# A change to a kernel

A Trainium2 kernel in raw Bass. Each change is traced through the code before it is run; then its result is given, and at the end why.

## The inputs

From the reference program:

~~~python
D_MODEL = 1024
BATCH = 1
SEQ = 256
DEPTH = 1
HEAD_DIM = 64
DIL_GROUPS = ((128, 1), (512, 4), (2048, 16))
DIL_HEADS_PER_GROUP = 4
DIL_HEADS = DIL_HEADS_PER_GROUP * len(DIL_GROUPS)
DIL_OUT = DIL_HEADS_PER_GROUP * HEAD_DIM
SB_HEADS = 8
SB_OUT = SB_HEADS * HEAD_DIM
ROPE_THETA = 500000.0
ROPE_DIMS = HEAD_DIM // 4
Q_BLOCK = 128
N_EXPERTS = 32
TOP_K = 4
D_EXPERT = D_MODEL
SWIGLU_ALPHA = 1.702
SWIGLU_LIMIT = 7.0
MOE_BLOCK = 256
NORM_EPS = 1e-6
NEG_INF = -1e30
IN_COLS = 3 * DIL_HEADS * HEAD_DIM + 3 * SB_HEADS * HEAD_DIM + 2 * D_MODEL
kernel_name = "hybrid_dilated_stickbreaking_moe_layer"
_drawn_inputs = setup_inputs
def setup_inputs(seed: int = 0) -> dict:
    key = jax.random.key(seed)
    ks = jax.random.split(key, 24)
    def normal(k, shape, scale):
        return jax.random.normal(k, shape, jnp.float32) * scale
    L, D, E, F = DEPTH, D_MODEL, N_EXPERTS, D_EXPERT
    positions = (jnp.arange(SEQ, dtype=jnp.int32)[None, :]
                 + jax.random.randint(ks[2], (BATCH, 1), 0, 4096, dtype=jnp.int32))
    return {
        "x": normal(ks[0], (BATCH, SEQ, D), 1.0),
        "c": normal(ks[1], (BATCH, D), 1.0),
        "positions": positions,
        "ada_w": normal(ks[3], (L, D, 6 * D), D ** -0.5),
        "ada_b": normal(ks[4], (L, 6 * D), 0.01),
        "norm_mix_pre": 1.0 + normal(ks[5], (L, D), 0.05),
        "norm_mix_post": 1.0 + normal(ks[6], (L, D), 0.05),
        "norm_ffn_pre": 1.0 + normal(ks[7], (L, D), 0.05),
        "norm_ffn_post": 1.0 + normal(ks[8], (L, D), 0.05),
        "w_in": normal(ks[9], (L, D, IN_COLS), D ** -0.5),
        "w_branch_a": normal(ks[10], (L, DIL_OUT, D), DIL_OUT ** -0.5),
        "w_branch_b": normal(ks[11], (L, SB_OUT, D), SB_OUT ** -0.5),
        "w_out": normal(ks[12], (L, D, D), D ** -0.5),
        "w_router": normal(ks[13], (L, D, E), D ** -0.5),
        "b_router": normal(ks[14], (L, E), 0.01),
        "w_up": normal(ks[15], (L, E, D, 2 * F), D ** -0.5),
        "b_up": normal(ks[16], (L, E, 2 * F), 0.01),
        "w_down": normal(ks[17], (L, E, F, D), F ** -0.5),
        "b_down": normal(ks[18], (L, E, D), 0.01),
    }
def setup_inputs(seed=0):
    import zlib
    import numpy as np
    out = dict(_drawn_inputs(seed))
    spreads = {}
    factors = {'b_up': 8.0, 'b_down': 8.0}
    for name, (base, spread) in spreads.items():
        noise = np.random.default_rng([zlib.crc32(name.encode()), seed]).standard_normal(out[name].shape)
        drawn = base * np.exp(spread * noise) if base else spread * noise
        out[name] = __import__('jax').numpy.asarray(drawn.astype(out[name].dtype))
    for name, factor in factors.items():
        out[name] = (out[name] * factor).astype(out[name].dtype)
    return out
~~~

## The kernel

This version passes the check below. Parts that the changes do not touch are left out, as marked.

~~~python
from contextlib import ExitStack
import numpy as np
import concourse.bass as bass
from concourse import mybir
ALU = mybir.AluOpType
ACT = mybir.ActivationFunctionType
F32 = mybir.dt.float32
I32 = mybir.dt.int32
AX_X = mybir.AxisListType.X
ds = bass.ds
P = 128
D = 1024
KT = D // P
T = 256
TT = T // P
HD = 64
NG, SLOTS = 3, 4
DIL_W = NG * SLOTS * HD
SB_H = 8
SB_W = SB_H * HD
QA, KA, VA = 0, DIL_W, 2 * DIL_W
QB = 3 * DIL_W
KB, VB = QB + SB_W, QB + 2 * SB_W
GA = QB + 3 * SB_W
GB = GA + D
HALF = 8
E = 32
# ... lines 28 to 34 left out
CW = 512
RING = 6
# ... lines 37 to 50 left out
        bank = 4
        for p, (G, _) in enumerate(PASSES[k]):
# ... lines 53 to 59 left out
def down_tiles(k, p):
    G = PASSES[k][p][0]
# ... lines 62 to 69 left out
C_ID = 0
# ... lines 71 to 73 left out
C_FIRST = C_FREQ + HALF
C_ONE, C_LE, C_GE, C_ST, C_NG, C_IOTA = (C_FIRST + i * P for i in range(6))
# ... lines 76 to 79 left out
C_W = C_STACK + E
R_ADAB, R_G = 0, 48
R_C = R_G + 4 * KT
R_N = R_C + KT
# ... lines 84 to 94 left out
    for tt in range(TT):
# ... lines 96 to 115 left out
    def add(self, name, bank):
        self.place[name] = (bank, self.count[bank])
        self.count[bank] += 1
    def bank(self, name):
        return self.place[name][0]
    def wait_free(self, eng, name):
        b, n = self.place[name]
        if not isinstance(n, int) or n > 0:
            eng.wait_ge(self.free[b], n)
    def wait_full(self, eng, name):
        b, n = self.place[name]
        eng.wait_ge(self.full[b], n + 1)
    def wait_read(self, eng, name):
        b, n = self.place[name]
        eng.wait_ge(self.free[b], n + 1)
def layer_kernel(nc, a, out):
    ctx = ExitStack()
    with ctx:
        def sb(name, width, dt=F32, rows=P):
            return ctx.enter_context(nc.sbuf_tensor(name, [rows, width], dt))
        def sem(name):
            return ctx.enter_context(nc.semaphore(name))
        ring = sb("ring", RING * KT * CW)
        cst = sb("cst", C_W)
        x_res = sb("x_res", TT * D)
        hT = sb("hT", KT * T)
# ... lines 142 to 144 left out
        grow = sb("grow", D)
# ... lines 146 to 149 left out
        cols = sb("cols", R_N)
        mod = sb("mod", 48)
        small = sb("small", 96)
# ... lines 153 to 159 left out
        ident = cst[:, C_ID:C_ID + P]
        ones = cst[:, C_ONE:C_ONE + P]
# ... lines 162 to 164 left out
        def slot(g):
            s = g % RING
            return ring[:, s * KT * CW:(s + 1) * KT * CW]
        def chunk(g, width=CW, kt=KT):
            return slot(g)[:, 0:kt * width].rearrange("p (k n) -> p k n", k=kt)
        x3 = x_res[:, :].rearrange("p (t d) -> p t d", t=TT)
        xn3 = xn[:, :].rearrange("p (t d) -> p t d", t=TT)
        hT3 = hT[:, :].rearrange("p (k t) -> p k t", k=KT)
        def region(at, shape):
            n = int(np.prod(shape))
            v = arena[:, at:at + n]
            if len(shape) == 2:
                v = v.rearrange("p (x y) -> p x y", x=shape[0])
            elif len(shape) == 3:
                v = v.rearrange("p (x y z) -> p x y z", x=shape[0], y=shape[1])
            return v
        qk = region(0, (TT, 2 * DIL_W))
        vtok = region(3072, (TT, DIL_W + SB_W))
        qkT = region(5632, (12, T))
        sbT = region(8704, (8, T))
        gates = region(10752, (16, T))
# ... lines 186 to 193 stand in the diff
        hidT = region(6144, (2, F))
        Y = hid
        S = region(10240, (TT, T))
        Sg = region(10752, (2, TT * P))
        GT = region(11264, (2, T))
        GTg = {4: hT[:, 0:4 * T].rearrange("p (g t) -> p g t", g=4),
               2: hT[:, 4 * T:6 * T].rearrange("p (g t) -> p g t", g=2)}
        xw = region(11776, (8, T))
        pick = yaT[:, :].rearrange("p (c m) -> p c m", c=4)
        lg = region(13824, (8, TT * E))
        posm = region(14336, (TT, E + 1))
        gate = region(14336 + 2 * (E + 1), (TT, E + 1))
        top = region(14336 + 4 * (E + 1), (TT, 8))
        posm2 = region(14336 + 4 * (E + 1) + 16, (TT, E + 1))
# ... lines 208 to 218 stand in the diff
        bank_free = [sem(f"bank_free{b}") for b in range(8)]
        slot_full = [sem(f"slot_full{s}") for s in range(RING)]
        ld_cst, ld_rows, ld_x, ld_pos, ld_small = map(sem, (
            "ld_cst", "ld_rows", "ld_x", "ld_pos", "ld_small"))
        xn_ready, ec_ready, silu_ready, ang_ready, rope_ready = map(sem, (
            "xn_ready", "ec_ready", "silu_ready", "ang_ready", "rope_ready"))
        rot_done, pick_ready, sb_na, sb_e, sb_ln = map(sem, (
# ... lines 226 to 233 stand in the diff
            "cls_ready", "s_ready", "g_ready", "sg_ready"))
        m_ready, act_ready, acc_done, out_ready, stored = map(sem, (
            "m_ready", "act_ready", "acc_done", "out_ready", "stored"))
        rms_ready, sq_ready = map(sem, (
            "rms_ready", "sq_ready"))
# ... lines 239 to 244 stand in the diff
        xe_full, xe_read = sem("xe_full"), sem("xe_read")
        chain = sem("chain")
        front = []
        where = {}
        def add_chunk(name, src, kt=KT, width=CW):
            where[name] = len(front)
            front.append((src.rearrange("(k p) n -> p k n", p=P), kt, width))
        ada = a["ada_w"][0]
# ... lines 253 to 271 stand in the diff
        for q in range(4):
            un.add(f"hT{q}", q)
        for m in range(4):
            un.add(f"ar{m}", 4 + m % 2)
        un.add("ada_a", 7)
        rot = []
        for n in ("sbq0", "sbq1", "sbk0", "sbk1", "sbv0", "sbv1", "qk00", "qk01", "qk10", "qk11", "qk20", "qk21",
                  "va00", "va01", "va1", "qkT0", "qkT1", "qkT2", "qkT3", "qkT4", "qkT5"):
# ... lines 280 to 286 left out
        for i in range(SLOTS):
# ... lines 288 to 290 left out
            for g in range(NG):
                un.add(f"pT{i}{g}", 5 + g)
            un.add(f"g{2 * i + 1}", 0)
            if i % 2:
# ... lines 295 to 313 stand in the diff
            un.add(n, b)
        un.add("gateT", 2)
        un.add("rank", 1)
        un.add("grow2a", 4)
        un.add("grow2b", 5)
# ... lines 319 to 330 stand in the diff
        def down_weights(kk):
            return slot(NF + 4 + kk // 4)[:, kk % 4 * D:(kk % 4 + 1) * D]
        def by_class(eng, cls, body, tag, root):
            only = [eng.engine]
# ... lines 335 to 367 left out
        block = ctx.enter_context(nc.Block())
        @block.sync
        def _(sp):
            rows = small_rows
            for r, name, count in ((R_C, "c", KT), (R_ADAB, "ada_b", 48), (R_G, "norm_mix_pre", KT),
                                   (R_G + KT, "norm_mix_post", KT), (R_G + 2 * KT, "norm_ffn_pre", KT),
                                   (R_G + 3 * KT, "norm_ffn_post", KT)):
                sp.dma_start(rows[r:r + count, :], a[name][0].rearrange("(k p) -> k p", p=P)).then_inc(ld_rows, 16)
            sp.dma_start(cst[:, 0:C_FIRST], a["cst"][:, 0:C_FIRST]).then_inc(ld_cst, 16)
            sp.dma_start(x3, a["x"][0].rearrange("(t p) d -> p t d", p=P)).then_inc(ld_x, 16)
            for g, (src, kt, width) in enumerate(front):
                if g >= RING:
                    sp.wait_ge(*released[names[g - RING]])
                sp.dma_start(chunk(g, width, kt), src).then_inc(slot_full[g % RING], 16)
            def up_load(e, kk):
                src = a["w_up"][0][ds(e, 1), kk * P:(kk + 1) * P, :]
                sp.dma_start(up_weights(kk), src.rearrange("e p n -> p (e n)")).then_inc(up_tile[kk], 16)
            def down_load(e, j):
                to = slot(NF + 4 + j // 2)[:, j % 2 * 2 * D:(j % 2 + 1) * 2 * D].rearrange("p (k n) -> p k n", k=2)
                src = a["w_down"][0][ds(e, 1), j * 2 * P:(j + 1) * 2 * P, :]
                sp.dma_start(to, src.rearrange("e (k p) n -> p (e k) n", p=P)).then_inc(dn_tile[j], 16)
            for kk in range(KT):
                if kk % 2 == 0:
                    sp.wait_ge(*released[names[NF + kk // 2 - RING]])
                up_load(0, kk)
            for j in range(FT // 2):
                if j % 2 == 0:
                    sp.wait_ge(*released[names[NF + 4 + j // 2 - RING]])
                down_load(0, j)
            with sp.Fori(1, E) as e:
                for kk in range(KT):
                    if kk < KT - 2:
                        sp.wait_ge(up_used, (KT - 2) * e - (KT - 2) + kk + 1)
                    elif kk == KT - 2:
                        sp.wait_ge(up_full, MAX_U * e)
                    up_load(e, kk)
                for j in range(FT // 2):
                    if j < FT // 2 - 1:
                        sp.wait_ge(dn_used, (FT // 2 - 1) * e - (FT // 2 - 1) + j + 1)
                    else:
                        sp.wait_ge(dn_full, MAX_D * e)
                    down_load(e, j)
            for tt in range(TT):
                sp.wait_ge(out_ready, 2 * (tt + 1))
                sp.dma_start(out[0, tt * P:(tt + 1) * P, :], xn3[:, tt, :]).then_inc(stored, 16)
            sp.wait_ge(stored, 16 * TT)
        @block.tensor
        def _(pe):
            def arrived(name):
                g = where[name]
                pe.wait_ge(slot_full[g % RING], 16 * (g // RING + 1))
                return g
            def fill(name, steps):
                un.wait_free(pe, name)
                for s in steps:
                    ins = pe.matmul(s[0], s[1], s[2], start=s[3], stop=s[4], skip_group_check=True)
                ins.then_inc(bank_full[un.bank(name)], 1)
            def turn(name, pairs):
                un.wait_free(pe, name)
                for o, i_, idn in pairs:
                    ins = pe.transpose(o, i_, idn)
                ins.then_inc(bank_full[un.bank(name)], 1)
            def bank(name):
                return ps[un.bank(name)]
# ... lines 432 to 434 left out
            def chan_unit(name, w, m0):
                r = []
                for m in range(2):
                    c0 = (m0 + m) * P
# ... lines 439 to 441 left out
            def ada_part(unit, ms, rows_sb):
                def rows(m):
                    name = f"ar{m}"
                    w = chunk(arrived(f"ada{m}"))
                    fill(name, [(bank(name)[32 * (k % 4):32 * (k % 4) + 32, :], silu_rep[:, k * 32:(k + 1) * 32],
                                 w[:, k, :], k < 4, k >= 4) for k in range(KT)])
                def columns(n, m):
                    un.wait_read(pe, f"ar{m}")
                    if n == 0:
                        un.wait_free(pe, unit)
                    for q in range(4):
                        ins = pe.matmul(bank(unit)[:, 4 * n + q:4 * n + q + 1],
                                        rows_sb[:, m % 2 * CW + q * P:m % 2 * CW + (q + 1) * P],
                                        cst[:, C_SEL:C_SEL + 1], start=True, stop=True, skip_group_check=True)
                    return ins
                pe.wait_ge(silu_ready, 1)
                for n, m in enumerate(ms):
                    rows(m)
                    if n:
                        columns(n - 1, ms[n - 1])
                columns(len(ms) - 1, ms[-1]).then_inc(bank_full[un.bank(unit)], 1)
# ... lines 463 to 472 left out
            for n in ("sbq", "sbk"):
                g = arrived(n)
                for m in range(2):
                    steps = chan_unit(f"{n}{m}", chunk(g), 2 * m)
                    if n == "sbq" and m == 0:
                        un.wait_free(pe, "sbq0")
                        for k in range(KT - 1):
                            if k % 2 == 0:
                                un.wait_read(pe, f"hT{k // 2}")
                            pe.matmul(steps[k][0], steps[k][1], steps[k][2], start=k == 0, stop=False,
                                      skip_group_check=True)
# ... lines 484 to 507 left out
            def sb_out(h):
# ... lines 509 to 517 left out
                if h % 2:
                    ins.then_inc(bank_full[un.bank(name)], 1)
            dil = [("qk00", "qk0", 0), ("qk01", "qk0", 1), ("qk10", "qk1", 0), ("qk11", "qk1", 1),
                   ("qk20", "qk2", 0), ("qk21", "qk2", 1), ("va00", "va0", 0), ("va01", "va0", 1)]
            for h in range(SB_H + 2):
                if h < len(dil):
                    unit, cname, tt = dil[h]
# ... lines 525 to 549 left out
            for i in range(SLOTS):
                if i == 0:
                    un.wait_read(pe, "qkT4")
                    un.wait_read(pe, "qkT5")
# ... lines 554 to 558 left out
                fill(f"s{i}2", [(ps[4][:, 0:T], qk_h[2][0][:, P:T], qk_h[2][1], True, True)])
                gate_unit(2 * i)
                pe.wait_ge(dl_p, i + 1)
                for g in range(NG):
                    b = bank(f"pT{i}{g}")
                    p1 = NG * P + g * T
                    turn(f"pT{i}{g}", [(b[:, 0:P], prob[:, g * P:(g + 1) * P], ident),
                                       (b[:, P:T], prob[:, p1:p1 + P], ident),
                                       (b[:, T:TRI], prob[:, p1 + P:p1 + T], ident)])
# ... lines 568 to 574 left out
                for g in range(NG):
                    h = g * SLOTS + i
                    pe.matmul(o[:, 0:T], vtok[:, 0, h * HD:(h + 1) * HD], probT[:, g, 0:T],
                              start=(g == 0), stop=False, skip_group_check=True)
                    ins = pe.matmul(o[:, P:T], vtok[:, 1, h * HD:(h + 1) * HD], probT[:, g, T:TRI],
# ... lines 580 to 585 stand in the diff
                un.wait_read(pe, n)
            for m in range(KT):
                b = bank(f"br{m}")
                fill(f"br{m}", [(b[:, 0:T], wa[:, k, m * P:(m + 1) * P],
                                        yaT[:, k * T:(k + 1) * T], k == 0, k == 1) for k in range(2)] +
                            [(b[:, T:2 * T], wb[:, k, m * P:(m + 1) * P],
                              ybT[:, k * T:(k + 1) * T], k == 0, k == 3) for k in range(4)])
            def y_unit(tt, dh):
                w = chunk(arrived(f"wo{dh}"))
                n = f"y{tt}{dh}"
# ... lines 596 to 617 stand in the diff
                if k % 2 == 0:
                    un.wait_read(pe, f"h2T{k // 2}")
                ins = pe.matmul(ps[2][E * (k % 4):E * (k % 4 + 1), 0:T], w_router_sb[:, k * E:(k + 1) * E], hT3[:, k, :],
                                start=k < 4, stop=k >= 4, skip_group_check=True)
            ins.then_inc(bank_full[2], 1)
            def turn_back(tt):
                for hf in range(2):
                    n = f"hb{tt}{hf}"
                    turn(n, [(bank(n)[:, k * P:(k + 1) * P], hT3[:, 4 * hf + k, tt * P:(tt + 1) * P], ident)
# ... lines 627 to 629 left out
            fill("logit", [s for tt in range(TT) for s in
                           [(ps[3][:, tt * E:(tt + 1) * E], lpT[:, tt * P:(tt + 1) * P], cst[:, C_STACK:C_STACK + E],
                             True, False),
                            (ps[3][:, tt * E:(tt + 1) * E], cst[0:1, C_ONE:C_ONE + P], b_router_sb[0:1, :],
                             False, True)]])
            turn_back(1)
            pe.wait_ge(sel_ready, 1)
            sel = lg[:, 2, :]
            fill("rank", [(ps[1][:, 0:E], tri_le, sel[:, 0:E], True, True),
                          (ps[1][:, E:2 * E], ones, sel[:, 0:E], True, False),
# ... lines 640 to 647 stand in the diff
            for b in range(4):
                tt, dh = b // 2, b % 2
                un.wait_free(pe, f"acc{b}")
                pe.matmul(ps[b][:, :], gT[0:E, tt * P:(tt + 1) * P], b_down_sb[:, dh * 512:(dh + 1) * 512],
                          start=True, stop=True, skip_group_check=True)
            for n in ("hb00", "hb01", "hb10", "hb11"):
                un.wait_read(pe, n)
            un.wait_read(pe, "grow2a")
            un.wait_read(pe, "grow2b")
            pe.wait_ge(cls_ready, 1)
            def gather(b, q, first, end):
                for i in range(2):
                    for tt in range(TT):
                        ins = pe.matmul(ps[b][:, i * T:i * T + end - first], h2[:, tt, (2 * q + i) * P:(2 * q + i + 1) * P],
                                        S[:, tt, first:end], start=(tt == 0), stop=(tt == 1), skip_group_check=True)
# ... lines 663 to 673 left out
            def body(e, k):
# ... lines 675 to 680 left out
                for count, missing in ((up_full, MAX_U - n_u), (ht_full, MAX_T - n_t), (dn_full, MAX_D - n_d),
                                       (xe_full, 0 if two else 4)):
                    if missing:
                        pe.sem_inc(count, missing)
# ... lines 685 to 697 left out
                def up_bias(u):
                    _, p, b, w, firsts, _ = units[u]
                    G, _ = passes[p]
# ... lines 701 to 705 left out
                def up_step(u, kk):
                    _, p, b, w, firsts, _ = units[u]
# ... lines 708 to 809 left out
        def _(act):
# ... lines 811 to 815 left out
            def root_mean_square(src, tt, dst, junk):
                n_sq[0] += 1
                act.activation(junk, src, ACT.Square, accum_out=small[:, dst + tt:dst + tt + 1]).then_inc(sq_ready, 1)
                act.wait_ge(sq_ready, n_sq[0])
                act.activation(small[:, dst + tt:dst + tt + 1], small[:, dst + tt:dst + tt + 1], ACT.Sqrt,
                               scale=1.0 / D, bias=cst[:, C_EPS:C_EPS + 1]).then_inc(rms_ready, 1)
# ... lines 822 to 825 left out
            act.activation(small[:, 8:16], cols[:, R_C:R_C + KT], ACT.Exp, scale=-1.0).then_inc(ec_ready, 1)
            act.wait_ge(ang_ready, 1)
            act.activation(rope[:, 4 * 16:6 * 16], rope[:, 2 * 16:4 * 16], ACT.Sin).then_inc(rope_ready, 1)
            def copy_out(name, dst, src=None):
                un.wait_full(act, name)
                b = ps[un.bank(name)]
                ins = act.activation(dst, b[:, :] if src is None else src, ACT.Copy)
                ins.then_inc(bank_free[un.bank(name)], 1)
            def two(ap):
                return ap.rearrange("p a b -> p (a b)")
            def ada_rows(ms, to):
                for m in ms:
                    copy_out(f"ar{m}", to[:, m % 2 * CW:(m % 2 + 1) * CW])
            ada_rows(range(4), grow)
            act.dma_start(cst[:, C_FIRST:], a["cst"][:, C_FIRST:]).then_inc(ld_cst, 16)
# ... lines 841 to 859 left out
            def sb_copy(p):
                copy_out(f"sbo{p}", ybT[:, p * T:(p + 1) * T], ps[un.bank(f"sbo{p}")][:, 0:T])
            dil = [("qk00", 0, 0), ("qk01", 1, 0), ("qk10", 0, 1), ("qk11", 1, 1), ("qk20", 0, 2), ("qk21", 1, 2),
                   ("va00", 0, 3), ("va01", 1, 3)]
            for h in range(SB_H + 2):
                if h < len(dil):
                    n, tt, c = dil[h]
                    dst = qk[:, tt, c * CW:(c + 1) * CW] if c < 3 else vtok[:, tt, 0:CW]
                    copy_out(n, dst)
                elif h == len(dil):
                    copy_out("va1", vtok[:, :, CW:DIL_W], ps[un.bank("va1")][:, :].rearrange("p (t n) -> p t n", t=TT))
                if h < SB_H:
                    sb_exp(h)
                if 1 <= h <= SB_H:
                    sb_weights(h - 1)
                if h >= 2 and h % 2 == 1:
# ... lines 876 to 881 stand in the diff
                act.wait_ge(dl_max, i + 1)
                act.activation(prob[:, 0:NG * P], prob[:, 0:NG * P], ACT.Exp, bias=small[:, 26:27], scale=SCALE,
                               accum_out=small[:, 28:29]).then_inc(dl_exp, 1)
                act.activation(prob[:, NG * P:], prob[:, NG * P:], ACT.Exp, bias=small[:, 27:28], scale=SCALE,
                               accum_out=small[:, 29:30]).then_inc(dl_exp, 1)
                gate_copy(2 * i)
                for g in range(NG):
                    copy_out(f"pT{i}{g}", probT[:, g, :], ps[un.bank(f"pT{i}{g}")][:, 0:TRI])
                gate_copy(2 * i + 1)
# ... lines 891 to 912 stand in the diff
                act.activation(lg[:, 1, tt * E:(tt + 1) * E], lg[:, 0, tt * E:(tt + 1) * E], ACT.Exp,
                               bias=small[:, 50 + tt:51 + tt]).then_inc(lexp_ready, 1)
# ... lines 915 to 923 stand in the diff
                                      ps[EXTRA_BANKS[q]][:, :].rearrange("p (i t) -> p i t", i=2)[:, :, 0:n - P],
                                      ACT.Copy)
            def tokens_out(banks, i):
                act.activation(XT[:, 4 * i:4 * i + 4, 0:P], ps[banks[i]][:, :].rearrange("p (k t) -> p k t", k=4),
# ... lines 928 to 933 left out
            def body(e, k):
# ... lines 935 to 939 left out
                act.sem_inc(sg_ready, MAX_U - n_u) if n_u < MAX_U else None
                if not two:
                    act.sem_inc(xe_read, 4)
                for p, (G, _) in enumerate(passes):
# ... lines 944 to 965 left out
        def _(v):
            n_chain = [0]
            def link(ins):
                n_chain[0] += 1
                ins.then_inc(chain, 1)
                v.wait_ge(chain, n_chain[0])
# ... lines 972 to 976 left out
            ins.then_inc(bank_free[7], 1)
# ... lines 978 to 982 left out
            v.sem_inc(xn_ready, 1)
# ... lines 984 to 987 left out
            v.tensor_copy(silu_rep[:, :].rearrange("p (k r) -> p k r", k=KT),
                          small[:, 0:8].rearrange("p (k r) -> p k r", r=1).broadcast_to([P, KT, 32])
                          ).then_inc(silu_ready, 1)
# ... lines 991 to 1001 left out
            for q, (quarter, add) in enumerate(((0.0, 0.0), (0.25, float(np.pi / 2)))):
                to = arg[:, q * n:(q + 1) * n]
# ... lines 1004 to 1011 left out
            v.sem_inc(ang_ready, 1)
            def mod_part(unit, m0, m1):
                un.wait_full(v, unit)
                ins = v.tensor_tensor(mod[:, m0:m1], ps[un.bank(unit)][:, 0:m1 - m0], cols[:, m0:m1], ALU.add)
                ins.then_inc(bank_free[un.bank(unit)], 1)
                un.wait_read(v, unit)
# ... lines 1018 to 1023 left out
            for q in range(4):
                un.wait_full(v, f"hT{q}")
# ... lines 1026 to 1029 left out
                ins.then_inc(bank_free[q], 1)
            def blocks(ap):
                return ap[:, 0:P], ap[:, T:TRI]
            def sb_first(h):
# ... lines 1034 to 1038 left out
                v.tensor_scalar(zs, z, SCALE, None, ALU.mult).then_inc(bank_free[un.bank(f"z{h}")], 1)
# ... lines 1040 to 1043 left out
            def sb_second(h):
# ... lines 1045 to 1050 left out
                v.sem_inc(sb_sp, 1)
            def sb_third(h):
# ... lines 1053 to 1055 left out
                ins.then_inc(bank_free[un.bank(f"c{h}")], 1)
# ... lines 1057 to 1060 left out
                v.sem_inc(sb_l, 1)
# ... lines 1062 to 1086 left out
            v.sem_inc(rot_done, 1)
            for i in range(SLOTS):
# ... lines 1089 to 1096 left out
                ins.then_inc(bank_free[2], 1)
# ... lines 1098 to 1101 left out
                ins.then_inc(bank_free[3], 1)
                un.wait_read(v, f"s{i}1")
                un.wait_full(v, f"s{i}2")
                ins = v.tensor_tensor_reduce(out=prob[:, TRI + 2 * T:TRI + 3 * T], in0=ps[4][:, 0:T],
                                             in1=cst[:, c + TRI + 2 * T:c + TRI + 3 * T], scale=1.0,
                                             scalar=small[:, 30:31], op0=ALU.add, op1=ALU.max,
                                             accum_out=small[:, 25:26])
                ins.then_inc(bank_free[4], 1)
                un.wait_read(v, f"s{i}0")
                un.wait_read(v, f"s{i}2")
                link(v.tensor_scalar(small[:, 26:28], small[:, 24:26], -SCALE, None, ALU.mult))
                v.sem_inc(dl_max, 1)
                v.wait_ge(dl_exp, 2 * (i + 1))
                link(v.reciprocal(small[:, 22:24], small[:, 28:30]))
                v.tensor_scalar(prob[:, 0:TRI], prob[:, 0:TRI], small[:, 22:23], None, ALU.mult)
                link(v.tensor_scalar(prob[:, TRI:], prob[:, TRI:], small[:, 23:24], None, ALU.mult))
                v.sem_inc(dl_p, 1)
            v.wait_ge(sig_ready, 4)
            for m in range(KT):
                un.wait_full(v, f"br{m}")
                b = ps[un.bank(f"br{m}")]
                v.tensor_tensor(brw[:, 2 * (m % 2), :], b[:, 0:T], gates[:, m, :], ALU.mult)
                ins = v.tensor_tensor(brw[:, 2 * (m % 2) + 1, :], b[:, T:2 * T], gates[:, KT + m, :], ALU.mult)
                ins.then_inc(bank_free[un.bank(f"br{m}")], 1)
                un.wait_read(v, f"br{m}")
# ... lines 1127 to 1145 stand in the diff
                for dh in range(2):
                    n_ = f"y{tt}{dh}"
                    w = xn3[:, tt, dh * 512:(dh + 1) * 512]
                    ins = v.scalar_tensor_tensor(out=w, in0=ps[un.bank(n_)][:, :], scalar=small[:, 38 + tt:39 + tt],
                                                 in1=grow[:, dh * 512:(dh + 1) * 512], op0=ALU.mult, op1=ALU.mult)
                    ins.then_inc(bank_free[un.bank(n_)], 1)
                    un.wait_read(v, n_)
                    r = x3[:, tt, dh * 512:(dh + 1) * 512]
                    link(v.tensor_tensor(r, r, w, ALU.add))
                    v.sem_inc(x1_ready, 1)
                v.wait_ge(rms_ready, 4 + 2 * tt)
                link(v.reciprocal(small[:, 42 + tt:43 + tt], small[:, 42 + tt:43 + tt]))
                v.tensor_scalar(xn3[:, tt, :], x3[:, tt, :], small[:, 42 + tt:43 + tt], None,
                                ALU.mult).then_inc(x1n_ready, 1)
            for q in range(4):
                un.wait_full(v, f"h2T{q}")
                for i in range(2):
                    k = 2 * q + i
# ... lines 1164 to 1171 stand in the diff
            ins.then_inc(bank_free[3], 1)
            un.wait_read(v, "logit")
            for tt in range(TT):
                ins = v.max(top[:, tt, :], logit[:, tt * E:(tt + 1) * E])
            link(ins)
            link(v.tensor_scalar(small[:, 50:52], top[:, :, 0:1].rearrange("p a b -> p (a b)"), -1.0, None, ALU.mult))
            v.sem_inc(lmax_ready, 1)
# ... lines 1179 to 1184 left out
            v.sem_inc(sel_ready, 1)
            v.wait_ge(lexp_ready, 2)
            link(v.tensor_tensor(expl, expl, sel, ALU.mult))
            link(v.tensor_reduce(small[:, 52:54], expl.rearrange("p (t e) -> p t e", t=TT), AX_X, ALU.add))
            link(v.reciprocal(small[:, 54:56], small[:, 52:54]))
# ... lines 1190 to 1192 left out
            for tt in range(TT):
                ins = v.tensor_scalar(gate[:, tt, 0:E], expl[:, tt * E:(tt + 1) * E], small[:, 54 + tt:55 + tt], None,
                                      ALU.mult)
            link(ins)
            v.sem_inc(gate_ready, 1)
            un.wait_full(v, "rank")
            for tt in range(TT):
                ins = v.tensor_tensor(lg[:, 4, tt * E:(tt + 1) * E], ps[1][:, tt * E:(tt + 1) * E],
                                      sel[:, tt * E:(tt + 1) * E], ALU.mult)
            ins = v.tensor_copy(lg[:, 5, 0:E], ps[1][:, 2 * E:3 * E])
            ins.then_inc(bank_free[1], 1)
# ... lines 1204 to 1206 left out
                v.tensor_scalar(posm64[:, tt, 0:E], lg[:, 4, tt * E:(tt + 1) * E], -1.0 - P // 2, None, ALU.add)
                v.tensor_scalar(posm2[:, tt, 0:E], lg[:, 4, tt * E:(tt + 1) * E], -1.0 - P, None, ALU.add)
            link(v.memset(lg[:, 6, 0:E + 1], 0.0))
            for least in CLASS_FROM:
# ... lines 1211 to 1216 stand in the diff
                for p, (G, t0) in enumerate(PASSES[k]):
                    slots = cst[:, {1: C_IOTA, 2: C_I64, 4: C_I32}[G]:][:, 0:P]
                    for tt in range(TT):
                        ins = v.tensor_scalar(Sg[:, p, tt * P:(tt + 1) * P], slots,
                                              {0: posm, 64: posm64, P: posm2}[t0][:, tt, ds(e, 1)],
                                              gate[:, tt, ds(e, 1)], ALU.is_equal, ALU.mult)
                ins.then_inc(s_ready, 1)
            v.wait_ge(cls_ready, 1)
            first = v.value_load(cls_i[0:1, 0:1])
            for k in range(NC):
                with v.If(first == k):
                    one_hot(0, k)
            un.wait_full(v, "hb11")
            v.memset(hT[:, 0:6 * T], 0.0).then_inc(gt_zero, 1)
            v.wait_ge(ld_small, 64)
            def body(e, k):
                passes, units = PASSES[k], up_units(k)
                n_u, n_t, n_d = len(units), len(TURN_BANKS[k]), sum(map(len, DOWN_BANKS[k]))
                base = MAX_U * e + MAX_U - n_u
                for count, missing in ((up_read, MAX_U - n_u), (g_ready, MAX_U - n_u), (m_ready, MAX_U - n_u),
                                       (act_ready, MAX_U - n_u), (ht_read, MAX_T - n_t), (dn_read, MAX_D - n_d)):
                    if missing:
                        v.sem_inc(count, missing)
                def clamped(u):
                    _, _, b, w, _, _ = units[u]
# ... lines 1242 to 1248 left out
                def finish(u):
                    _, p, _, w, _, to = units[u]
                    h = w // 2
                    v.wait_ge(sg_ready, base + u + 1)
                    v.tensor_tensor(xw[:, 6 + u % 2, 0:h], xw[:, u % 2, 0:h], xw[:, 4 + u % 2, 0:h],
                                    ALU.mult).then_inc(m_ready, 1)
                    v.wait_ge(m_ready, base + u + 1)
                    v.scalar_tensor_tensor(out=hid[:, p, to:to + h], in0=xw[:, 2 + u % 2, 0:h], scalar=1.0,
                                           in1=xw[:, 6 + u % 2, 0:h], op0=ALU.add, op1=ALU.mult).then_inc(act_ready, 1)
# ... lines 1258 to 1271 left out
                for p, (G, _) in enumerate(passes):
                    w = min(D // G, CW)
                    for d, b in enumerate(DOWN_BANKS[k][p]):
# ... lines 1275 to 1277 left out
            def expert(e, root):
                cls = v.value_load(cls_i[0:1, ds(e, 1)])
                v.wait_ge(xg_full, 2 * e + 1)
                v.tensor_copy(pick, ident[:, ds(e * 4, 4)].rearrange("p (c m) -> p c m", m=1).broadcast_to(
                    [P, 4, P])).then_inc(pick_ready, 1)
                v.wait_ge(xg_full, 2 * e + 2)
                v.wait_ge(gt_full, e + 1)
                v.wait_ge(xe_full, 4 * e + 4)
                following = v.value_load(cls_i[0:1, ds(e + 1, 1)])
                return [by_class(v, following, lambda k: one_hot(e + 1, k), "hot", root),
# ... lines 1288 to 1301 stand in the diff
    from concourse.bass_utils import run_bass_kernel_spmd as _run
    nc = _bacc.Bacc("TRN2", target_bir_lowering=False, num_devices=1)
    arrays, a = {}, {}
    for name, value in list(inputs.items()) + [("cst", constants())]:
# ... lines 1306 to 1312 left out
~~~

## The check

Each version is built for the chip and then run in the instruction-level simulator with its race detector on. The run must end, and the outputs must be finite and agree with the reference within bounds. A version can fail by a data race, a semaphore race, a deadlock, NaN or inf, wrong values, a read of memory that it has not written, or a refusal by the build. The simulator fills memory that was never written with NaN and refuses most reads of bytes that still belong to an earlier tile. The race detector takes semaphore waits and drains, with what follows from them, as order. Queue order serves between TensorE's matmuls and transposes, except in the row-tile case below; on another engine it does not order a compute instruction's write after an earlier compute instruction's read, whatever the distance. It also counts as data races, when nothing orders them, two engines on one PSUM bank and 32-partition quadrant, reads included; two matmuls from different row tiles of one tiling mode into one bank and quadrant; and two Pool instructions in which different Q7 cores both read or both write the same 16 partitions, the cores being counted from each operand's start partition. A wait on an engine's compute instruction covers its earlier compute instructions. Most reads of SBUF or PSUM bytes last written under another tensor's name are refused, padding included.

## Change 1, to the kernel above

~~~diff
--- before.py
+++ after.py
@@ -186,8 +186,8 @@
         sbw = region(10752, (10, TRI))
         prob = xn[:, 0:NG * P + NG * T]
         probT = region(8704, (NG, TRI))
-        merged = region(0, (KT, T))
-        brw = region(2048, (4, T))
+        merged = region(5632, (KT, T))
+        brw = region(7680, (4, T))
         h2 = region(8192, (TT, D))
         XT = region(2048, (KT, T))
         hid = region(4096, (2, F))
@@ -208,11 +208,12 @@
         posm64 = region(0, (TT, E + 1))
         gT = region(14592, (T,))
         lpT = region(10240, (T,))
+        ada_sums = [grow[:, 0:CW], grow[:, CW:D]] + [region(i * CW, (CW,)) for i in (0, 1, 2, 3, 8, 9)]
         row2 = region(4096, (D,))
+        gain1 = region(2048, (D,))
+        gain2 = region(3072, (D,))
         def junk(tt):
             return arena[:, 8192 + tt * D:8192 + (tt + 1) * D]
-        diag1 = hT[:, 0:D]
-        diag2 = region(2048, (D,))
         psum = ctx.enter_context(nc.psum_tensor("psum", [P, 8 * 512], F32))
         ps = [psum[:, b * 512:(b + 1) * 512] for b in range(8)]
         bank_full = [sem(f"bank_full{b}") for b in range(8)]
@@ -226,8 +227,8 @@
             "rot_done", "pick_ready", "sb_na", "sb_e", "sb_ln"))
         sb_sp, sb_l, sb_w, dl_max, dl_exp = map(sem, (
             "sb_sp", "sb_l", "sb_w", "dl_max", "dl_exp"))
-        dl_p, sig_ready, merged_ready, diag_ready, x1_ready = map(sem, (
-            "dl_p", "sig_ready", "merged_ready", "diag_ready", "x1_ready"))
+        dl_p, sig_ready, merged_ready, x1_ready = map(sem, (
+            "dl_p", "sig_ready", "merged_ready", "x1_ready"))
         x1n_ready, sel_ready, lexp_ready, lmax_ready, gate_ready = map(sem, (
             "x1n_ready", "sel_ready", "lexp_ready", "lmax_ready", "gate_ready"))
         cls_ready, s_ready, g_ready, sg_ready = map(sem, (
@@ -239,6 +240,8 @@
         up_full, up_read, dn_full, dn_read, ht_full, ht_read, gt_full, gt_read, xg_full, xg_read = map(sem, (
             "up_full", "up_read", "dn_full", "dn_read", "ht_full", "ht_read", "gt_full", "gt_read",
             "xg_full", "xg_read"))
+        ada_sum, sum_zero, ld_bias, ld_gain, pool_chain = map(sem, (
+            "ada_sum", "sum_zero", "ld_bias", "ld_gain", "pool_chain"))
         up_tile = [sem(f"up_tile{i}") for i in range(KT)]
         dn_tile = [sem(f"dn_tile{i}") for i in range(FT // 2)]
         up_used, dn_used, gt_zero = sem("up_used"), sem("dn_used"), sem("gt_zero")
@@ -253,19 +256,27 @@
         w_in = a["w_in"][0]
         for m in range(4):
             add_chunk(f"ada{m}", ada[:, m * CW:(m + 1) * CW])
-        for name, c0 in (("sbq", QB), ("sbk", KB), ("sbv", VB), ("qk0", 0), ("qk1", CW), ("qk2", 2 * CW), ("va0", VA)):
+        def add_ada(m):
+            add_chunk(f"ada{m}", ada[:, m * CW:(m + 1) * CW])
+        def add_in(name, c0):
             add_chunk(name, w_in[:, c0:c0 + CW])
+        for name, c0 in (("sbq", QB), ("sbk", KB), ("sbv", VB)):
+            add_in(name, c0)
+        for m in range(3):
+            if m < 2:
+                add_ada(4 + m)
+            add_in(f"qk{m}", m * CW)
+        add_in("va0", VA)
         add_chunk("va1", w_in[:, VA + CW:VA + DIL_W], KT, DIL_W - CW)
         for m in range(4):
-            add_chunk(f"gate{m}", w_in[:, GA + m * CW:GA + (m + 1) * CW])
+            add_in(f"gate{m}", GA + m * CW)
+            add_ada(6 + m)
         add_chunk("wa", a["w_branch_a"][0], 2, D)
         add_chunk("wb", a["w_branch_b"][0], 4, D)
         add_chunk("wo0", a["w_out"][0][:, 0:CW])
-        for m in range(4, 10):
-            add_chunk(f"ada{m}", ada[:, m * CW:(m + 1) * CW])
         add_chunk("wo1", a["w_out"][0][:, CW:D])
-        for m in range(10, 12):
-            add_chunk(f"ada{m}", ada[:, m * CW:(m + 1) * CW])
+        for m in (10, 11):
+            add_ada(m)
         NF = len(front)
         un = Units(bank_full, bank_free)
         un.add("rows", 7)
@@ -295,19 +306,14 @@
                 un.add(f"dlo{i // 2}", 1)
         for m in range(KT):
             un.add(f"br{m}", 2 + m % 4)
-        for m in range(4, 10):
-            un.add(f"ar{m}", 4 + m % 2)
-        un.add("ada_b", 6)
         un.add("grow1a", 6)
         un.add("grow1b", 7)
+        un.add("ada_b", 1)
         for dh in range(2):
             for tt in range(TT):
                 un.add(f"y{tt}{dh}", 2 * tt + dh)
         for q in range(4):
             un.add(f"h2T{q}", 4 + q)
-        un.add("ar10", 0)
-        un.add("ar11", 1)
-        un.add("ada_c", 0)
         un.add("lpart", 2)
         un.add("logit", 3)
         for n, b in (("hb00", 4), ("hb01", 5), ("hb10", 6), ("hb11", 7)):
@@ -319,12 +325,14 @@
         for b in range(4):
             un.add(f"acc{b}", b)
         released = {}
-        for name, unit in [(f"ada{m}", f"ar{m}") for m in range(12)] + [("sbq", "sbq1"), ("sbk", "sbk1"),
+        for name, unit in [(f"ada{m}", f"ar{m}") for m in range(4)] + [("sbq", "sbq1"), ("sbk", "sbk1"),
                            ("sbv", "sbv1"), ("qk0", "qk01"), ("qk1", "qk11"), ("qk2", "qk21"), ("va0", "va01"),
                            ("va1", "va1"), ("gate0", "g1"), ("gate1", "g3"), ("gate2", "g5"), ("gate3", "g7"),
                            ("wa", "br7"), ("wb", "br7"), ("wo0", "y10"), ("wo1", "y11")]:
             b, n = un.place[unit]
             released[name] = (bank_full[b], n + 1)
+        for m in range(4, 12):
+            released[f"ada{m}"] = (ada_sum, m - 3)
         names = sorted(where, key=where.get)
         def up_weights(kk):
             return slot(NF + kk // 2)[:, kk % 2 * 2 * F:(kk % 2 + 1) * 2 * F]
@@ -580,6 +588,19 @@
                                     start=False, stop=(g == NG - 1), skip_group_check=True)
                 if i % 2:
                     ins.then_inc(bank_full[un.bank(name)], 1)
+            def spread(unit, rows_, half):
+                fill(unit, [(bank(unit)[:, :], ones, rows_[:, half * CW:(half + 1) * CW], True, True)])
+            pe.wait_ge(ada_sum, 2)
+            spread("grow1a", grow, 0)
+            spread("grow1b", grow, 1)
+            pe.wait_ge(ada_sum, 6)
+            un.wait_free(pe, "ada_b")
+            for m in range(6, 10):
+                for q in range(4):
+                    c = 4 * (m - 6) + q
+                    ins = pe.matmul(bank("ada_b")[:, c:c + 1], ada_sums[m - 4][:, q * P:(q + 1) * P],
+                                    cst[:, C_ONE:C_ONE + 1], start=True, stop=True, skip_group_check=True)
+            ins.then_inc(bank_full[1], 1)
             ga_, gb_ = arrived("wa"), arrived("wb")
             wa, wb = chunk(ga_, D, 2), chunk(gb_, D, 4)
             for n in ("sbo0", "sbo1", "sbo2", "sbo3", "dlo0", "dlo1"):
@@ -596,22 +617,19 @@
                 fill(n, [(bank(n)[:, :], merged[:, k, tt * P:(tt + 1) * P], w[:, k, :], k == 0, k == KT - 1)
                          for k in range(KT)])
             pe.wait_ge(merged_ready, 1)
-            y_unit(0, 0)
-            y_unit(1, 0)
-            ada_part("ada_b", range(4, 10), grow)
-            def spread(unit, n, dg, half):
-                pe.wait_ge(diag_ready, n)
-                fill(unit, [(bank(unit)[:, :], ones, dg[:, half * 512:(half + 1) * 512], True, True)])
-            y_unit(0, 1)
-            spread("grow1a", 1, diag1, 0)
-            spread("grow1b", 1, diag1, 1)
-            y_unit(1, 1)
-            ada_part("ada_c", range(10, 12), row2)
-            pe.wait_ge(x1n_ready, 2)
-            for q in range(4):
-                turn(f"h2T{q}", [(ps[4 + q][:, i * T + tt * P:i * T + (tt + 1) * P],
-                                  xn3[:, tt, (2 * q + i) * P:(2 * q + i + 1) * P], ident)
-                                 for i in range(2) for tt in range(TT)])
+            for tt in range(TT):
+                for dh in range(2):
+                    y_unit(tt, dh)
+            for tt in range(TT):
+                pe.wait_ge(x1n_ready, tt + 1)
+                for q in range(4):
+                    if tt == 0:
+                        un.wait_free(pe, f"h2T{q}")
+                    for i in range(2):
+                        ins = pe.transpose(ps[4 + q][:, i * T + tt * P:i * T + (tt + 1) * P],
+                                           xn3[:, tt, (2 * q + i) * P:(2 * q + i + 1) * P], ident)
+                    if tt == TT - 1:
+                        ins.then_inc(bank_full[4 + q], 1)
             pe.wait_ge(ld_small, 64)
             un.wait_free(pe, "lpart")
             for k in range(KT):
@@ -640,8 +658,9 @@
                           (ps[1][:, E:2 * E], tri_le, sel[:, E:2 * E], False, True),
                           (ps[1][:, 2 * E:3 * E], ones, sel[:, 0:E], True, False),
                           (ps[1][:, 2 * E:3 * E], ones, sel[:, E:2 * E], False, True)])
-            spread("grow2a", 2, diag2, 0)
-            spread("grow2b", 2, diag2, 1)
+            pe.wait_ge(ada_sum, 8)
+            spread("grow2a", row2, 0)
+            spread("grow2b", row2, 1)
             pe.wait_ge(gate_ready, 1)
             turn("gateT", [(ps[2][0:E, tt * P:(tt + 1) * P], gate[:, tt, 0:E], ident) for tt in range(TT)])
             un.wait_read(pe, "gateT")
@@ -876,6 +895,7 @@
                     sb_copy((h - 2) // 2)
             for u in range(6):
                 copy_out(f"qkT{u}", two(qkT[:, 2 * u:2 * u + 2, :]))
+            act.dma_start(gain1, a["norm_mix_post"][0:1, :].broadcast_to([P, D])).then_inc(ld_gain, 16)
             def gate_copy(n):
                 copy_out(f"g{n}", two(gates[:, 2 * n:2 * n + 2, :]))
             for i in range(SLOTS):
@@ -891,22 +911,17 @@
                 if i % 2:
                     p = i // 2
                     copy_out(f"dlo{p}", yaT[:, p * T:(p + 1) * T], ps[un.bank(f"dlo{p}")][:, 0:T])
+            act.dma_start(gain2, a["norm_ffn_post"][0:1, :].broadcast_to([P, D])).then_inc(ld_gain, 16)
             un.wait_read(act, "g7")
             for q in range(4):
                 act.activation(two(gates[:, 4 * q:4 * q + 4, :]), two(gates[:, 4 * q:4 * q + 4, :]),
                                ACT.Sigmoid).then_inc(sig_ready, 1)
-            ada_rows(range(4, 10), grow)
-            copy_out("grow1a", grow[:, 0:512])
-            copy_out("grow1b", grow[:, 512:D])
             for tt in range(TT):
                 for dh in range(2):
                     un.wait_full(act, f"y{tt}{dh}")
                 root_mean_square(psum[:, 2 * tt * 512:(2 * tt + 2) * 512], tt, 38, junk(tt))
-                if tt == 1:
-                    ada_rows(range(10, 11), row2)
                 act.wait_ge(x1_ready, 2 * tt + 2)
                 root_mean_square(x3[:, tt, :], tt, 42, junk(tt))
-            ada_rows(range(11, 12), row2)
             copy_out("lpart", lpT, ps[2][:, 0:T])
             act.wait_ge(lmax_ready, 1)
             for tt in range(TT):
@@ -915,9 +930,6 @@
             for tt in range(TT):
                 for hf in range(2):
                     copy_out(f"hb{tt}{hf}", h2[:, tt, hf * 512:(hf + 1) * 512])
-            act.wait_ge(x1_ready, 4)
-            copy_out("grow2a", grow[:, 0:512])
-            copy_out("grow2b", grow[:, 512:D])
             copy_out("gateT", gT[0:E, :], ps[un.bank("gateT")][0:E, 0:T])
             def extra_out(q, n):
                 return act.activation(XT[:, 2 * q:2 * q + 2, P:n],
@@ -1127,19 +1139,18 @@
                 ins = v.tensor_tensor(merged[:, m, :], brw[:, 2 * (m % 2), :], brw[:, 2 * (m % 2) + 1, :], ALU.add)
             link(ins)
             v.sem_inc(merged_ready, 1)
-            def diagonals(dst, m0, gain, wait=None):
-                link(v.tensor_tensor(small[:, 80:88], mod[:, m0:m0 + KT],
-                                     cols[:, R_G + gain * KT:R_G + (gain + 1) * KT], ALU.mult))
-                for k in range(KT):
-                    ins = v.tensor_scalar(dst[:, k * P:(k + 1) * P], ident, small[:, 80 + k:81 + k], None, ALU.mult)
-                link(ins)
-                v.sem_inc(diag_ready, 1)
-            mod_part("ada_b", 16, 40)
-            un.wait_full(v, "g7")
-            diagonals(diag1, 16, 1)
+            def gate_rows(n, gain):
+                v.wait_ge(ld_gain, 16 * n)
+                for dh, unit in enumerate((f"grow{n}a", f"grow{n}b")):
+                    un.wait_full(v, unit)
+                    ins = v.tensor_tensor(grow[:, dh * CW:(dh + 1) * CW], ps[un.bank(unit)],
+                                          gain[:, dh * CW:(dh + 1) * CW], ALU.mult)
+                    ins.then_inc(bank_free[un.bank(unit)], 1)
+                un.wait_read(v, f"grow{n}a")
+                un.wait_read(v, f"grow{n}b")
+            mod_part("ada_b", 24, 40)
             scale_cols(72, 32, 2)
-            un.wait_read(v, "grow1a")
-            un.wait_read(v, "grow1b")
+            gate_rows(1, gain1)
             for tt in range(TT):
                 v.wait_ge(rms_ready, 3 + 2 * tt)
                 link(v.reciprocal(small[:, 38 + tt:39 + tt], small[:, 38 + tt:39 + tt]))
@@ -1164,8 +1175,6 @@
                     ins = v.tensor_scalar(hT3[:, k, :], ps[4 + q][:, i * T:(i + 1) * T], small[:, 72 + k:73 + k],
                                           mod[:, 24 + k:25 + k], ALU.mult, ALU.add)
                 ins.then_inc(bank_free[4 + q], 1)
-            mod_part("ada_c", 40, 48)
-            diagonals(diag2, 40, 3)
             un.wait_full(v, "logit")
             logit, expl, sel, rest = lg[:, 0, :], lg[:, 1, :], lg[:, 2, :], lg[:, 3, :]
             ins = v.tensor_copy(logit, ps[3][:, 0:TT * E])
@@ -1211,6 +1220,7 @@
                 link(v.scalar_tensor_tensor(out=lg[:, 6, 0:E], in0=lg[:, 5, 0:E], scalar=least - 0.5,
                                             in1=lg[:, 6, 0:E], op0=ALU.is_ge, op1=ALU.add))
             v.tensor_copy(cls_i[:, :], lg[:, 6, 0:E + 1]).then_inc(cls_ready, 1)
+            gate_rows(2, gain2)
             def one_hot(e, k):
                 for tt in range(TT):
                     v.tensor_scalar(S[:, tt, :], iota, posm[:, tt, ds(e, 1)], None, ALU.is_equal)
@@ -1288,14 +1298,44 @@
                         by_class(v, cls, lambda k: body(e, k), "dve", root)]
             experts(v, "dve", expert)
             rstd(small[:, 46:48], 4)
-            un.wait_read(v, "grow2a")
-            un.wait_read(v, "grow2b")
             for tt in range(TT):
                 for dh in range(2):
                     w = xn3[:, tt, dh * 512:(dh + 1) * 512]
                     link(v.scalar_tensor_tensor(out=w, in0=ps[2 * tt + dh][:, :], scalar=small[:, 46 + tt:47 + tt],
                                                 in1=grow[:, dh * 512:(dh + 1) * 512], op0=ALU.mult, op1=ALU.mult))
                     v.tensor_tensor(w, w, x3[:, tt, dh * 512:(dh + 1) * 512], ALU.add).then_inc(out_ready, 1)
+        @block.gpsimd
+        def _(pool):
+            n_chain = [0]
+            def sum_of(m, first):
+                g = where[f"ada{m}"]
+                pool.wait_ge(slot_full[g % RING], 16 * (g // RING + 1))
+                w, to = chunk(g), ada_sums[m - 4]
+                for k in range(KT):
+                    if k == 0 and first:
+                        ins = pool.tensor_scalar(to, w[:, k, :], small[:, k:k + 1], None, ALU.mult)
+                    else:
+                        ins = pool.scalar_tensor_tensor(out=to, in0=w[:, k, :], scalar=small[:, k:k + 1], in1=to,
+                                                        op0=ALU.mult, op1=ALU.add)
+                    n_chain[0] += 1
+                    ins.then_inc(pool_chain, 1)
+                    pool.wait_ge(pool_chain, n_chain[0])
+                pool.sem_inc(ada_sum, 1)
+            def gates_of(n, rows_, m):
+                pool.memset(rows_, 0.0).then_inc(sum_zero, 1)
+                pool.wait_ge(sum_zero, n)
+                pool.dma_start(rows_[0:1, :], a["ada_b"][0:1, m * CW:m * CW + D]).then_inc(ld_bias, 16)
+                pool.wait_ge(ld_bias, 16 * n)
+                sum_of(m, False)
+                sum_of(m + 1, False)
+            pool.wait_ge(silu_ready, 1)
+            un.wait_full(pool, "ada_a")
+            gates_of(1, grow[:, :], 4)
+            un.wait_full(pool, "qkT5")
+            for m in range(6, 10):
+                sum_of(m, True)
+            un.wait_full(pool, "dlo1")
+            gates_of(2, row2, 10)
 _OUT = (1, T, D)
 def kernel(**inputs):
     import concourse.bacc as _bacc
~~~

### Trace

**Step 1, hunks in order.**
- `merged` goes to arena 5632..7680 and `brw` to 7680..8704.
- New views: `ada_sums` (grow halves; arena 0..2048; 4096..5120), `gain1` 2048..3072, `gain2` 3072..4096. `diag1` and `diag2` go.
- `diag_ready` goes. `ada_sum`, `sum_zero`, `ld_bias`, `ld_gain`, `pool_chain` come.
- The `front` order changes. Units `ar4`..`ar11` and `ada_c` go, and `ada_b` moves to bank 1. `released` for ada4..11 becomes `(ada_sum, m - 3)`.
- PE: `spread` and `ada_b` come before br; the y order and the h2T loop change; grow2 waits for `ada_sum` 8.
- ACT: two gain DMAs are added, the ada/grow copies go.
- DVE: `gate_rows` replaces `diagonals`.
- A new Pool block forms weighted sums.

**Step 2, ring order and deadlock.** The indices run: ada0-3 0..3, sbq 4, sbk 5, sbv 6, ada4 7, qk0 8, ada5 9, qk1 10, qk2 11, va0 12, va1 13, gate0 14, ada6 15, gate1 16, ada7 17, gate2 18, ada8 19, gate3 20, ada9 21, wa 22, wb 23, wo0 24, wo1 25, ada10 26, ada11 27. NF stays 28. Can a load wait on a later one?
- Load 13 needs ada4 (`ada_sum` ≥ 1), which needs `ada_a` only.
- Load 15 needs ada5 (≥ 2). Load 21 needs ada6 (≥ 3), which needs `qkT5`, whose weights sit at 8..11.
- Loads 23, 25 and 27 need counts 4, 5 and 6.
- Loads 28..31 need wa, wb, wo0, wo1, and the down slots need counts 7 and 8.

Pool reaches 7 and 8 after `dlo1`, which PE signals before its br stage. No cycle appears.

**Step 3, Pool sums.** `gates_of(1, grow[:, :], 4)` memsets, waits `sum_zero` 1, loads the bias row into partition 0, waits `ld_bias` 16, then accumulates. For m=4, `to` is `ada_sums[0]`, the first half of `grow`; for m=5 the second. Bias columns 2048..3071 are modulation columns 16..23, and m=10 gives 5120, columns 40..47. Every sum step waits `pool_chain`, so the in-place accumulation is ordered. The second bias DMA is issued only after the first `wait_ge(ld_bias, 16)` passed, so each wait has one possible set of increments. Operands lie in SBUF and start at partition 0, so neither the PSUM ban nor a Q7 partition mismatch arises. Is the old `grow` still read? `un.wait_full(pool, "ada_a")` follows PE's last column matmul, and PE had waited for ACT's copies.

**Step 4, arena reuse.**
- Sums 6..9 overwrite arena 0..2048, part of `qk`, after `wait_full(pool, "qkT5")`, hence after the transposes. `merged` no longer lies there.
- `row2`, 4096..5120, overlaps `vtok`, whose last reads precede the `dlo1` increment.
- `gain1` overlaps `qk`; ACT issues its load after `copy_out("qkT5")`. `gain2` overlaps `vtok`; it is issued after `copy_out("dlo1")`.
- `merged` and `brw` cover `qkT` exactly, 5632..8704. DVE writes them only after br is full, later than the score matmuls on PE.
- `junk(0)`, 8192..9216, meets `brw`'s upper half. ACT writes it after y is full, and y waits `merged_ready`, set after a linked add.
- `XT`, 2048..4096, covers both gains. PE's `un.wait_read(pe, "grow2a")` and `"grow2b"` before gathering hold that back until DVE has read `gain2`.

**Step 5, PSUM.** `spread` uses banks 6 and 7 after pT, through `wait_free` in `fill`. `ada_b` writes 16 columns of bank 1 after `dlo1` is free; `c = 4 * (m - 6) + q` runs 0..15, matching `mod[:, 24:40]`. y01 then waits for `mod_part`'s free. In the h2T loop, tt=0 waits free once per bank, the tt=1 trip increments full, and DVE reads only then. wo0's last use is y10 and wo1's is y11, matching `released`. All close.

**Step 6, `grow` after the sums.** `gate_rows(1, ...)` writes each half after that half's full count, when PE's read of it has ended. `gate_rows(2, ...)` rewrites it after the y loop, whose readers each end in `un.wait_read(v, n_)`. The final loop reads after both grow2 waits. The removed `un.wait_full(v, "g7")` guarded `diag1` in hT, which is gone. Ordered.

**Step 7, `ld_gain`.** Both loads increment one semaphore:
`act.dma_start(gain1, ...).then_inc(ld_gain, 16)` and
`act.dma_start(gain2, ...).then_inc(ld_gain, 16)`.
The consumer is `v.wait_ge(ld_gain, 16 * n)`: n=1 waits for 16, n=2 for 32. Is gain1 known complete before gain2 is issued? `ld_gain` is a name new in this diff, and the only waits on it are DVE's. Between the two issues ACT waits on bank counts, `dl_max` and the like, none of which depends on gain1 landing. DVE's first wait comes after the br loop, and PE reaches br only after `dlo1`; nothing makes ACT wait for DVE's wait before issuing gain2.

So both loads may be in flight when DVE waits for 16. Both come from ACT; does that queue order them? The Trainium skill's DMA page says completion is not FIFO per issuing engine, and that two in-flight DMAs sharing one semaphore let a wait for the first be filled by the second's increments. Value 16 can therefore come from gain2, or from a mixture, while `gain1` is partly stale. This does not close.

**Step 8, comparison with the other shared counts.** The printed `stored` wait and the `ld_small` 64 waits are for a total, `slot_full` has a single load outstanding per slot because of `released`, and `ld_bias` is drained between uses. `ld_gain` alone has an intermediate threshold with two unordered producers. In time the first load has the whole dilated loop to land, so values would probably be right in a run; the detector's rule concerns order, not timing.

**Step 9, weighing.** Arena, PSUM, ring and arithmetic hold on the printed lines. The fault is the `ld_gain` wait for 16, which two unordered DMAs can satisfy. It is structural, present on every schedule, and a read of `gain1` lacking order follows from the same place. The forecast is a semaphore race reported at DVE's `gate_rows(1, gain1)` wait; the remaining doubt is whether the detector takes the same queue's completions as ordered.

Verdict before the run: it fails with a semaphore race (chance of passing: 17 in 100).

### Result

The version was refused by the build.

~~~text
ValueError: I-4374: Engine Pool is invalid for TensorScalarPtr instruction. Must be DVE. A scalar_tensor_tensor runs only on the Vector engine (DVE), and the compiler refuses the program. Use nc.vector.scalar_tensor_tensor
  line 1307, in layer_kernel: @block.gpsimd
  line 1333, in _: gates_of(1, grow[:, :], 4)
  line 1329, in gates_of: sum_of(m, False)
  line 1318, in sum_of: ins = pool.scalar_tensor_tensor(out=to, in0=w[:, k, :], scalar=small[:, k:k + 1], in1=to,
~~~

## Trying a fix

The build refuses `pool.scalar_tensor_tensor` in `sum_of`: that instruction runs only on DVE. `gates_of(1, grow[:, :], 4)` calls `sum_of(m, False)`, so k = 0 already takes the `else` branch that the change added. A repair can keep the weighted sums on Pool with instructions it may run. One `tensor_tensor` can multiply the whole chunk in place by the broadcast `small[:, 0:KT]`; eight additions, or a copy and seven, then build the sum. The neighbouring `pool.tensor_scalar` with a column scalar risks a similar refusal, so it goes too. Working in the ring slot needs no scratch, since only Pool uses ada4 to ada11 there. Step 7's unordered `ld_gain` loads remain a separate fault; one cure is for ACT to wait for 16 before issuing `gain2`.

~~~diff
--- before.py
+++ after.py
@@ -912,4 +912,5 @@
                     p = i // 2
                     copy_out(f"dlo{p}", yaT[:, p * T:(p + 1) * T], ps[un.bank(f"dlo{p}")][:, 0:T])
+            act.wait_ge(ld_gain, 16)
             act.dma_start(gain2, a["norm_ffn_post"][0:1, :].broadcast_to([P, D])).then_inc(ld_gain, 16)
             un.wait_read(act, "g7")
@@ -1312,10 +1313,12 @@
                 pool.wait_ge(slot_full[g % RING], 16 * (g // RING + 1))
                 w, to = chunk(g), ada_sums[m - 4]
-                for k in range(KT):
-                    if k == 0 and first:
-                        ins = pool.tensor_scalar(to, w[:, k, :], small[:, k:k + 1], None, ALU.mult)
+                factor = small[:, 0:KT].rearrange("p (k r) -> p k r", r=1).broadcast_to([P, KT, CW])
+                for k in range(-1, KT):
+                    if k < 0:
+                        ins = pool.tensor_tensor(w, w, factor, ALU.mult)
+                    elif k == 0 and first:
+                        ins = pool.tensor_copy(to, w[:, k, :])
                     else:
-                        ins = pool.scalar_tensor_tensor(out=to, in0=w[:, k, :], scalar=small[:, k:k + 1], in1=to,
-                                                        op0=ALU.mult, op1=ALU.add)
+                        ins = pool.tensor_tensor(to, to, w[:, k, :], ALU.add)
                     n_chain[0] += 1
                     ins.then_inc(pool_chain, 1)
~~~

Pool now issues only copies, fills, DMAs and two-input arithmetic, all in SBUF from partition 0. Each of the nine steps waits for `pool_chain`, and `ada_sum` rises only afterwards, so the slot is not reloaded under the in-place product. The added ACT wait puts `gain2`'s increment after `gain1`'s, without a cycle. What remains is the three-dimensional broadcast on Pool and a fault hidden behind the refusal, likely in left-out uses of `small`, the arena or `grow`. Chance of passing: 70 in 100.

The patched version passed the check.

The run confirms that the Pool block builds with `tensor_tensor` and `tensor_copy`, and that the whole version passes; the patched version was not run on a chip. The patch cures the refusal for the check. Not tested alone are the ACT wait on `ld_gain` and the removal of `pool.tensor_scalar`, whose refusal was only a risk. The wait keeps the two gain loads from being in flight together; a second semaphore, one for each load, would mend the count without it.

## Why change 1 failed

The rule that decides comes from the message: a `scalar_tensor_tensor` runs only on the Vector engine. Before the change every printed one was issued on `v`, and the weighted sums were matmuls on PE.

The second fault was in `ld_gain` and was never reported. A wait for 16 is safe from an increment that it did not count only if that increment is ordered after the wait, or after the increments that it counted. The load of `gain2` was ordered after neither. With `act.wait_ge(ld_gain, 16)` before its issue it follows the whole count of `gain1`.

On a chip. The build refuses this version, so no program exists and nothing reaches a chip.

The trace in hindsight. Step 3 went wrong. It closed operand legality with "Operands lie in SBUF and start at partition 0, so neither the PSUM ban nor a Q7 partition mismatch arises". That tests where the operands lie, and assumes without checking that Pool has the instruction at all. Every other printed `scalar_tensor_tensor` is issued on `v`, so the engine name alone marked this call for a check.

Steps 7 and 9 forecast a semaphore race on `ld_gain`. The reasoning holds by the ordering rule for a wait and agrees with the Trainium skill's DMA page, but the build stopped before any simulation, and the patched version had the ACT wait already, so no run reports this race. Step 9 ranked it first and left the build out of the ranking. The index and arena counts in steps 2 and 4 recount correctly.

To carry over. When a change moves arithmetic to another engine, check each instruction by name against what that engine may run, before checking its operands and ordering. `scalar_tensor_tensor` is refused on Pool, while a `tensor_tensor` product with a broadcast factor, followed by `tensor_tensor` additions, was accepted here. A build refusal also hides whatever the simulator would have found, so a race that the trace has shown should be mended in the same patch.
